# A change to a kernel

A Trainium2 kernel in raw Bass. Each change is traced through the code before it is run; then its result is given, and at the end why.

## The inputs

From the reference program:

~~~python
D_MODEL = 1024
BATCH = 1
SEQ = 128
DEPTH = 2
DEC_BATCH = 1
DEC_SEQ = 512
PAST_LEN = 128
GRID_W = 64
N_BRANCH = 4
BR_W = 256
MLA_H = 4
MLA_NOPE = 64
MLA_ROPE = 32
MLA_V = 64
MLA_Q_LORA = 256
MLA_KV_LORA = 128
GDN_H = 4
GDN_DK = 64
GDN_DV = 64
GDN_CHUNK = 64
SHORT_K = 3
HY_W = 256
HY_BANDS = 16
HY_EMB = 1 + 2 * HY_BANDS
HY_FH = 64
HY_SLOW_DECAY = math.log(1e-2) / 1.5
HY_FAST_DECAY = math.log(1e-2) / 0.3
DA_H = 4
DA_DK = 32
DA_DV = 64
D_FF = 4 * D_MODEL
ROPE_BASE = 10000.0
Q_BLOCK = 128
EPS = 1e-6
IN_SPLITS = (MLA_Q_LORA, MLA_KV_LORA, MLA_ROPE,
             GDN_H * GDN_DK, GDN_H * GDN_DK, GDN_H * GDN_DV, GDN_H * GDN_DV, 2 * GDN_H, 2 * GDN_H,
             3 * HY_W,
             DA_H * 2 * DA_DK, DA_H * 2 * DA_DK, DA_H * DA_DV,
             N_BRANCH * D_MODEL)
kernel_name = 'hybrid_diffusion_prefix_trunk'
~~~

The reference program's inputs, by name, type and shape:

~~~text
x_prompt: float32 [1, 128, 1024]
x_sample: float32 [1, 512, 1024]
cache_mla_ckv: float32 [1, 2, 128, 128]
cache_mla_kpe: float32 [1, 2, 128, 32]
cache_diff_k: float32 [1, 2, 128, 4, 2, 32]
cache_diff_v: float32 [1, 2, 128, 4, 64]
state_gdn: float32 [1, 2, 2, 4, 64, 64]
c: float32 [1, 1024]
c_ctx: float32 [1024]
w_ada: float32 [2, 1024, 6144]
b_ada: float32 [2, 6144]
norm_mix_w: float32 [2, 1024]
norm_mlp_w: float32 [2, 1024]
w_in: float32 [2, 1024, 7088]
mla_q_norm_w: float32 [2, 256]
mla_w_uq: float32 [2, 256, 384]
mla_kv_norm_w: float32 [2, 128]
mla_w_ukv: float32 [2, 128, 512]
gdn_conv_w: float32 [2, 3, 768]
gdn_a_log: float32 [2, 2, 4]
gdn_dt_bias: float32 [2, 2, 4]
gdn_norm_w: float32 [2, 64]
hy_conv_w: float32 [2, 3, 768]
hy_conv_b: float32 [2, 768]
hy_f_w1: float32 [2, 33, 64]
hy_f_b1: float32 [2, 64]
hy_f_w2: float32 [2, 64, 64]
hy_f_b2: float32 [2, 64]
hy_f_w3: float32 [2, 64, 512]
hy_f_freq: float32 [2, 64]
hy_d: float32 [2, 256]
da_lq1: float32 [2, 32]
da_lk1: float32 [2, 32]
da_lq2: float32 [2, 32]
da_lk2: float32 [2, 32]
da_norm_w: float32 [2, 64]
w_branch: float32 [2, 4, 256, 1024]
w_out: float32 [2, 1024, 1024]
mlp_w1: float32 [2, 1024, 4096]
mlp_w2: float32 [2, 4096, 1024]
final_norm_w: float32 [1024]
~~~

## The kernel

This version passes the check below. Parts that the changes do not touch are left out, as marked.

~~~python
import math
from contextlib import ExitStack
import numpy as np
import concourse.bass as bass
from concourse import mybir
F32 = mybir.dt.float32
F32R = mybir.dt.float32r
ALU = mybir.AluOpType
ACT = mybir.ActivationFunctionType
AX = mybir.AxisListType
P = 128
D = 1024
KC = D // P
# ... lines 14 to 24 left out
RING = 4
N_EARLY, N_LATE = 16, 32
LANDING = (0, 6, 11, 14, 16)
N_ADA = N_EARLY + N_LATE
N_WIN, N_GATE, N_OUT = 24, 32, 8
GROUPS = 4
# ... lines 31 to 38 left out
N_BLOCKS = B_MLP + GROUPS * N_GROUP
PER_SLOT = N_BLOCKS // RING
def mlp_at(q):
    return B_MLP + q + (q + 2) // 4
def early_at(j):
    return B_MLP + 5 * j + 2
W_GATE, W_OUT, W_MLP = N_WIN, N_WIN + N_GATE, N_WIN + N_GATE + N_OUT
WHOLE = 2
GROUP_PAIRS = KC // 2
PAIRS = GROUPS * GROUP_PAIRS
N_HIGH = W_MLP + 2 * WHOLE + 7 * (PAIRS - WHOLE) + GROUPS * KC
N_LOW = W_MLP + 2 * WHOLE + GROUPS * KC
FIRST_HIGHS = ("S1", "S2", "S3", "A11", "A12", "A22", "S4")
NEXT_HIGHS = ("A11", "A22", "S1", "S2", "S3", "A12", "S4")
FIRST_LOWS = ("S1", "S3", "A11", "A12", "S2", "S4")
NEXT_LOWS = ("A11", "S1", "A12", "S3", "S2", "S4")
SUMS = ("S1", "S2", "S3", "S4")
def first_pair(g):
    return g * GROUP_PAIRS if g else WHOLE
def is_first(p):
    return p == first_pair(p // GROUP_PAIRS)
def order_of_highs():
    order = [(0, j) for j in range(2 * WHOLE)]
    for g in range(GROUPS):
        for p in range(first_pair(g), (g + 1) * GROUP_PAIRS):
            order += [(p, n) for n in (FIRST_HIGHS if is_first(p) else NEXT_HIGHS)]
        order += [(g, KC + m) for m in range(KC)]
    return {key: W_MLP + n + 1 for n, key in enumerate(order)}
# ... lines 67 to 97 left out
    def __init__(self, sem, per_layer, base=0, unit=1):
        self.sem, self.per_layer, self.base, self.unit = sem, per_layer, base, unit
    def nth(self, l, n):
        return self.sem, (l * self.per_layer + (self.base + n)) * self.unit
class Chain:
    def __init__(self, eng, sem, per_layer):
        self.eng, self.sem, self.per_layer, self.n, self.l = eng, sem, per_layer, 0, 0
    def link(self, ins):
        ins.then_inc(self.sem, 1)
        self.n += 1
        self.eng.wait_ge(self.sem, self.l * self.per_layer + self.n)
def trunk(nc, ins, outs, links):
    ctx = ExitStack()
    with ctx:
# ... lines 112 to 139 left out
            con = mixer.enter_context(nc.sbuf_tensor("con", [P, CON_W], F32))
# ... lines 141 to 284 left out
        block_done = signal("block_done", N_BLOCKS, RING + N_EARLY)
# ... lines 286 to 413 left out
        op_sum = signal("weight_quadrants_summed", 4 * (PAIRS - WHOLE))
        op_low_in = signal("quadrant_operand_low_ready", 6 * (PAIRS - WHOLE))
        prod_done = signal("quadrant_product_ps", 7 * (PAIRS - WHOLE))
        quad_in = signal("quadrant_sums_taken", 5 * (PAIRS - WHOLE))
        hid_relu = signal("hid_relu_and_first_products_kept", 2 * WHOLE + 4 * (PAIRS - WHOLE))
# ... lines 419 to 428 left out
        def pair_at(p):
            return mlp_at(2 * (p % GROUP_PAIRS)) + p // GROUP_PAIRS * N_GROUP
        def block_high(l, g, q):
            return w_high_in.nth(l, HIGH_AT[g, q])
        def low_no(g, q):
            before = (2 * WHOLE + KC + (g - 1) * KC) if g else 0
            return W_MLP + before + (q if q < 2 * WHOLE and g == 0 else q - KC + (0 if g else 2 * WHOLE)) + 1
        def block_low(l, g, q):
            return w_low_in.nth(l, low_no(g, q))
        def op_high(l, p, name):
            return w_high_in.nth(l, HIGH_AT[p, name])
        def op_low(l, p, name):
            if name == "A22":
                return block_done.nth(l, pair_at(p) + 2)
            lows = FIRST_LOWS if is_first(p) else NEXT_LOWS
            return op_low_in.nth(l, 6 * (p - WHOLE) + lows.index(name) + 1)
        def summed(l, p, name):
            return op_sum.nth(l, 4 * (p - WHOLE) + SUMS.index(name) + 1)
        def product_done(l, p, i):
            return prod_done.nth(l, 7 * (p - WHOLE) + i)
        def quadrant_in(l, p, i):
            return quad_in.nth(l, 5 * (p - WHOLE) + i)
        def relu_in(l, p, i):
            return hid_relu.nth(l, 2 * WHOLE + 4 * (p - WHOLE) + i)
        def whole_at(l, j):
            return block_done.nth(l, mlp_at(j) + 1)
        def second_at(l, g, m):
            return block_done.nth(l, mlp_at(KC + m) + g * N_GROUP + 1)
# ... lines 457 to 465 left out
        def op_slots(p, name):
            if name == "S1":
                return of_512(con_high[:, at_s1:at_s1 + 512]), of_512(con_high[:, at_s1 + 512:at_s1 + 1024])
            if name == "S2":
                return of_512(flow_high[:, 0:512]), of_512(flow_high[:, 512:1024])
            if name == "S3":
                return ring_low[:, 0:2, KC:KC + 2, :], ring_low[:, 2:4, KC:KC + 2, :]
            if name == "A22" and p % 2 == 0:
                at = at_t + KC * HALF
                return of_512(par_high[:, at:at + 512]), of_512(con_high[:, at_s1 + 1024:at_s1 + 1536])
            b, k = {"A11": (0, 0), "A12": (0, 4), "A22": (1, 0), "S4": (1, 4)}[name]
            return quad4(w_high[:, b, k:k + 4]), quad4(w_low[:, b, k:k + 4])
        def sum_slot(name):
            if name == "S1":
                return of_512(con[:, at_s1 + 512:at_s1 + 1024])
            if name == "S2":
                return of_512(arena[:, 2 * KC * T + 2 * T + 512:2 * KC * T + 2 * T + 1024])
            if name == "S3":
                return ring[:, 2:4, KC:KC + 2, :]
            at = 2 * KC * T + FLOW + 3 * KC * P + 4 * P
            return of_512(arena[:, at:at + 512])
        def raw_quadrant(p, name):
            j = (pair_at(p) + (name[1] == "2")) % RING
            k = 4 * (name[2] == "2")
            return quad4(ring[:, j, k:k + 4, :])
# ... lines 491 to 550 left out
        def _(sp):
            sp.dma_start(cond[:], ins["cond"]).then_inc(cond_in.sem, 16)
            sp.dma_start(con[:, 0:CON_FIRST], ins["const"][:, 0:CON_FIRST]).then_inc(const_in.sem, 16)
            sp.dma_start(x[:], ins["x"]).then_inc(x_in.sem, 16)
            def load(l, place, dram, at, subs, more=0):
                sp.wait_ge(block_done.sem, l * N_BLOCKS + more + (N_EARLY + place + 1))
# ... lines 557 to 563 left out
            for j in range(RING):
                n, m = LANDING[j], LANDING[j + 1]
                src = ins["w_early"][DEPTH - 1, n:m].rearrange("o p s -> p o s")
                dst = first_weights[:, n * KC:m * KC].rearrange("p (o s) m -> p o (s m)", s=KC)
                sp.dma_start(dst, src).then_inc(ring_in[j].sem, 16)
            for j in range(RING):
                sp.wait_ge(ring_in[j].sem, 16)
                src = ins["w_in"][0, j:j + 1].rearrange("o p (s m) -> p (o s) m", m=P)
                sp.dma_start(ring[:, j, 0:KC, :], src).then_inc(ring_in[j].sem, 16)
            for l in range(DEPTH):
                if l:
                    stream(l, 0, 0, N_WIN, ins["w_in"], KC)
                else:
                    stream(l, RING, RING, N_WIN - RING, ins["w_in"], KC)
                with sp.Fori(0, KC) as d:
                    for n in range(4):
                        load(l, B_GATE + 2 * n, ins["w_gate"], bass.ds(d * 4 + n, 1), 10, d * 8)
                        load(l, B_GATE + 2 * n + 1, ins["w_late"], bass.ds(d * 4 + n, 1), KC, d * 8)
                stream(l, B_OUT, 0, N_OUT, ins["w_out"], KC)
                with sp.Fori(0, GROUPS) as g:
                    for q in range(2 * KC):
                        load(l, mlp_at(q), ins["w_mlp"], bass.ds(g * (2 * KC) + q, 1), KC, g * N_GROUP)
                        if q % 4 == 1:
                            load(l, early_at(q // 4), ins["w_early"], bass.ds(g * RING + q // 4, 1), KC, g * N_GROUP)
# ... lines 588 to 592 left out
        def _(pool):
            g = nc.gpsimd
            pool.wait_ge(x_in.sem, 16)
            pool.dma_start(par[:, 0:PAR_FIRST], ins["par"][DEPTH - 1][:, 0:PAR_FIRST]).then_inc(params_in.sem, 16)
            held(pool, block_done.sem, RING + LANDING[-2])
            pool.dma_start(con[:, CON_FIRST:CON_W], ins["const"][:, CON_FIRST:CON_W]).then_inc(const_rest_in.sem, 16)
            pool.dma_start(par[:, PAR_FIRST:PAR_W], ins["par"][DEPTH - 1][:, PAR_FIRST:PAR_W])\
                .then_inc(const_rest_in.sem, 16)
            def low_part(l, n, slot, ready=None):
                pool.wait_ge(*(ready or w_high_in.nth(l, n + 1)))
                step = 2 if l == 0 and n < 2 else KC
                for k in range(0, KC, step):
                    last = g.tensor_tensor(w_low[:, n % 2, k:k + step], ring[:, slot, k:k + step, :],
                                           w_high[:, n % 2, k:k + step].bitcast(F32), ALU.subtract)
                last.then_inc(w_low_in.sem, 1)
            def projection_low(l, i):
                pool.wait_ge(*proj_high_in.nth(l, i + 1))
                at = 2 * i % RING
                g.tensor_tensor(ring_low[:, at, KC:KC + 2, :], ring[:, at, KC:KC + 2, :], w_proj[:].bitcast(F32), ALU.subtract)\
                    .then_inc(proj_low_in.sem, 1)
            for l in range(DEPTH):
                held(pool, *residual.nth(l, 0))
                held(pool, *block_done.nth(l, 0))
                pool.dma_start(zf, ins["dft"][0:33, at_z:DFT_W]).then_inc(z_in.sem, 16)
                pool.dma_start(dft[:, 0:at_z], ins["dft"][:, 0:at_z]).then_inc(dft_in.sem, 16)
                for n in range(2):
                    low_part(l, n, n)
                held(pool, *x_scaled.nth(l, KC))
                pool.dma_start(x_kept, x[:]).then_inc(x_out.sem, 16)
                for n in range(2, 8):
                    low_part(l, n, n % RING)
                for f in range(2):
                    pool.wait_ge(*sums_in.nth(l, f + 1))
                    g.tensor_tensor(hspec[:, f, 0], sums[:, f, :, 0], sums[:, f, :, 1], ALU.add)
                    g.tensor_tensor(hspec[:, f, 1], sums[:, f, :, 0], sums[:, f, :, 1], ALU.subtract)\
                        .then_inc(hspec_ready.sem, 1)
                for f in range(2):
                    pool.wait_ge(*v_steps.nth(l, 2 * f + 2))
                    g.tensor_tensor(yspec[f][:, 0], parts[:, f, 0], parts[:, f, 1], ALU.add)
                    g.tensor_tensor(yspec[f][:, 1], parts[:, f, 0], parts[:, f, 1], ALU.subtract)\
                        .then_inc(yspec_ready.sem, 1)
                for n in range(8, 14):
                    low_part(l, n, n % RING)
# ... lines 636 to 682 left out
                scan_keys(2)
                mask(4)
                scan_values(3)
                scan_keys(3)
                scan_values(4)
                pool.wait_ge(*o_ps.nth(l, 3))
                low_part(l, 14, 14 % RING)
                def store(name, src, complete, done):
                    held(pool, *complete)
                    dst = outs[name][bass.ds(l, 1)]
                    dst = dst.rearrange("o p c w -> p (o c) w") if name == "dk" else dst.rearrange("o p w -> p (o w)")
                    pool.dma_start(dst, src).then_inc(done.sem, 16)
                def pad(u):
                    _, hh, tt = FU[u]
                    if u >= 2:
                        held(pool, *s_ps.nth(l, U + 2 * (u - 1)))
                    for m in range(2):
                        g4 = hh * 2 + m
                        rows = slice(32 * (g4 % 4), 32 * (g4 % 4) + 32)
                        last = g.tensor_copy(q_pad[u % 2][rows, g4 % 4], d_q[rows, g4 // 4, tt * P:(tt + 1) * P])
                    last.then_inc(q_padded.sem, 1)
                pool.wait_ge(*o_ps.nth(l, 5))
                low_part(l, 15, 15 % RING)
                store("state", last_state.rearrange("p d q v -> p (d q v)"), scan_done.nth(l, 5), stored)
                low_part(l, 16, 16 % RING)
                low_part(l, 17, 17 % RING)
                held(pool, *gdn_done.nth(l, 1))
                for i in range(2):
                    last = g.memset(q_pad[i], 0.0)
                last.then_inc(q_padded.sem, 1)
                for n in range(18, N_WIN):
                    low_part(l, n, n % RING)
                store("ckv", m_ckv[:, T:KEYS], mla_n.nth(l, 2), stored)
                store("kpe", kpe[64:96, T:KEYS], mla_n.nth(l, 2), stored)
                store("dk", d_k[:, :, T:KEYS], dense_out.nth(l, 22), stored_kv)
                low_part(l, W_GATE, 0)
                store("dv", d_v[:, 5], dv_in.nth(l, 3), stored_kv)
                held(pool, *q_padded.nth(l, 0))
                held(pool, *d_rot_in.nth(l, 2))
                def gate_part(q):
                    i, c = divmod(q, 5)
                    if c == 2:
                        projection_low(l, i)
                        low_part(l, W_GATE + i + 1, 2 * (i + 1) % RING)
                def query_pad(u, q):
                    held(pool, *w_low_in.nth(l, W_GATE + (q + 2) // 5 + 1))
                    pad(u)
                    held(pool, *q_padded.nth(l, u + 1))
                gate_part(0)
                gate_part(1)
                for w in range(U):
                    for r in range(2):
                        for q in parts_ahead(3 * w + r):
                            gate_part(q)
                        if 0 <= 2 * w + r + 2 - U < U:
                            query_pad(2 * w + r + 2 - U, PLACES[3 * w + r + 1])
                    for q in parts_ahead(3 * w + 2):
                        gate_part(q)
                for i in range(N_FLOW, N_GATE):
                    if i + 1 < N_GATE:
                        low_part(l, W_GATE + i + 1, 2 * (i + 1) % RING)
                    projection_low(l, i)
                    d = i - (N_GATE - KC)
                    if d < 0:
                        continue
                    held(pool, *merged_ready.nth(l, d + 1))
                    if d:
                        held(pool, *x_back.nth(l, d))
                    pool.dma_start(x[:, d], x_kept[:, d]).then_inc(x_back.sem, 16)
                    if d + 1 == KC:
                        held(pool, *stored.nth(l, 3))
# ... lines 754 to 766 stand in the diff
            pool.wait_ge(params_in.sem, (2 * DEPTH - 1) * 16)
        @block.tensor
        def _(pe):
            mm = nc.tensor.matmul
            def split_part(out, par_, k, w_, x_, first=False, final=False):
                for s in range(2):
                    last = mm(out[:, s, 0:HALF], w_[:, par_, k, :], x_[:, k, s * HALF:(s + 1) * HALF], start=first,
                              stop=final)
                return last
            def split_tile(out, par_, k, x_high, x_low):
                for w_, x_ in ((w_high, x_high), (w_high, x_low), (w_low, x_high)):
                    for s in range(2):
                        last = mm(out[:, s, 0:HALF], w_[:, par_, k, :],
                                  x_[:, k, s * HALF:(s + 1) * HALF], start=k == 0 and x_ is x_high and w_ is w_high,
                                  stop=k == KC - 1 and w_ is w_low)
                return last
            def dense_split(out, par_, x_high, x_low, low_ready, ready=None):
                for k in range(KC):
                    if ready:
                        pe.wait_ge(*ready(k))
                    split_part(out, par_, k, w_high, x_high, k == 0)
                    split_part(out, par_, k, w_high, x_low)
                pe.wait_ge(*low_ready)
                for k in range(KC):
                    last = split_part(out, par_, k, w_low, x_high, False, k == KC - 1)
                last.then_inc(block_done.sem, 1)
            def landed(l, place, turns=0):
                j = place % RING
                pe.wait_ge(ring_in[j].sem, (l * PER_SLOT + turns + (1 + place // RING + 1)) * 16)
            def rows_of(out, tiles, j=0, of=1):
                at = 2 * (PACK - 1 - j)
                for k in range(KC):
                    last = mm(out[32 * (k % 4):32 * (k % 4) + 32], cond_pad[:, k, at:at + 32], tiles[:, k, :],
                              start=j == 0 and k < 4, stop=j == of - 1 and k >= 4, skip_group_check=True)
                return last
            def turn_rows(l, out, n, pack=1, more=0):
                pe.wait_ge(rows_in.sem, l * N_TURN + more + (n + 1))
                mm(out, rows_kept[:, n % 2], c_("sel")[:, 0:2 * pack], start=True, stop=True).then_inc(turned_ps.sem, 1)
            def first_norm_sum():
                pe.wait_ge(squares_in.sem, KC - 1)
                for a, b in SEGS:
                    last = mm(psD[:, 0, a:b], c_("ones"), h[:, KC - 1, a:b], start=True, stop=True)
                last.then_inc(sumsq_done.sem, 1)
            def norm_sum(l, at_end):
                pe.wait_ge(*squares_in.nth(l, (1 + at_end) * (KC - 2)))
                for a, b in SEGS:
                    mm(psD[:, 0, a:b], c_("ones"), h[:, KC - 2, a:b], start=True, stop=False)
                pe.wait_ge(*x_squared.nth(l, (2 + at_end) * KC))
                for a, b in SEGS:
                    last = mm(psD[:, 0, a:b], c_("ones"), h[:, KC - 1, a:b], start=False, stop=True)
                last.then_inc(sumsq_done.sem, 1)
            def filter_first(l):
                pe.wait_ge(const_rest_in.sem, 32)
                pe.wait_ge(*params_in.nth(l, 1))
                pe.wait_ge(*z_in.nth(l, 1))
                out = psA[0:64, 2:4, :].rearrange("p b n -> p (b n)")
                for a, b in SEGS:
                    last = mm(out[:, a:b], p_("w1", slice(0, 33)), zf[:, a:b], start=True, stop=True)
                last.then_inc(filt_ps.sem, 1)
            def first_blocks(l, which):
                n = W_MLP if which else 0
                for kk in range(0, KC, 2):
                    for b in range(2):
                        if kk == 0:
                            if which:
                                pe.wait_ge(*residual.nth(l, 7 + b))
                            pe.wait_ge(*w_low_in.nth(l, n + b + 1))
                        for k in (kk, kk + 1):
                            if b == 0:
                                pe.wait_ge(*h_high_in.nth(l, which * KC + k + 1))
                            split_part(dense_banks(b), b, k, w_high, h_high, k == 0)
                            split_part(dense_banks(b), b, k, w_low, h_high)
                for b in range(2):
# ... lines 840 to 845 left out
                    last.then_inc(block_done.sem, 1)
# ... lines 847 to 850 left out
            for _ in range(RING):
                pe.nop().then_inc(block_done.sem, 1)
# ... lines 853 to 952 left out
            def gdn(l):
# ... lines 954 to 1179 left out
                def projection_parts(a, b):
# ... lines 1181 to 1188 left out
                    if b == 3 * KC:
                        last.then_inc(block_done.sem, 1)
# ... lines 1191 to 1290 left out
            def projected(l, i, out):
# ... lines 1292 to 1302 left out
                last.then_inc(block_done.sem, 2)
# ... lines 1304 to 1496 left out
            def quadrant_pair(l, p, early=None):
                def product(i, out, name, b_high, b_low, fresh):
                    w_, rest = op_slots(p, name)
                    pe.wait_ge(*op_high(l, p, name))
# ... lines 1501 to 1511 left out
                def total(i):
                    if p == WHOLE:
# ... lines 1514 to 1516 left out
                g = p // GROUP_PAIRS
                if p == WHOLE:
                    pe.wait_ge(*hid_relu.nth(l, 2 * WHOLE - 1))
                elif is_first(p):
# ... lines 1521 to 1523 left out
                product(1, q_x, "A11", *part(0, 0), True)
                product(2, q_y, "S2", *total(2), True)
                if p == WHOLE:
                    pe.wait_ge(*hid_relu.nth(l, 2 * WHOLE))
                elif is_first(p):
# ... lines 1529 to 1531 left out
                product(3, q_q, "S1", *total(1), True)
                if not is_first(p):
                    pe.wait_ge(*quadrant_in(l, p - 1, 5))
                product(4, q_r, "S3", *total(3), True)
                if early is not None:
                    pe.wait_ge(*op_low(l, p, "A22"))
                    early()
                pe.wait_ge(*quadrant_in(l, p, 1))
                product(5, q_x, "A12", *part(1, 0), False)
                pe.wait_ge(*quadrant_in(l, p, 2))
                product(6, q_q, "S4", *part(1, 1), False)
                pe.wait_ge(*quadrant_in(l, p, 3))
                product(7, q_r, "A22", *total(4), False)
            def mlp_group(l, g):
                def early(j):
                    landed(l, early_at(j), g * (N_GROUP // RING))
                    rows_of(psA[:, 1, 0:P], ring[:, early_at(j) % RING], j, PACK).then_inc(block_done.sem, 1)
# ... lines 1549 to 1551 left out
                if g == 0:
                    first_blocks(l, 1)
                    early(0)
                    for j in range(2, 2 * WHOLE):
                        pe.wait_ge(*block_high(l, 0, j))
                        pe.wait_ge(*hid_relu.nth(l, j - 1))
                        dense_split(dense_banks(j % 2), j % 2, h_high, h_low, block_low(l, 0, j))
                for p in range(first_pair(g), (g + 1) * GROUP_PAIRS):
                    i = p % GROUP_PAIRS
                    quadrant_pair(l, p, (lambda: early(i // 2)) if i % 2 == 0 and (g or i) else None)
                last_pair = (g + 1) * GROUP_PAIRS - 1
                for m in range(KC):
                    pe.wait_ge(*block_high(l, g, KC + m))
# ... lines 1565 to 1578 left out
            for i in range(N_EARLY // RING):
                for j in range(RING):
# ... lines 1581 to 1583 left out
                    rows_of(psA[:, i, 0:P], first_weights[:, n * KC:(n + 1) * KC], j, PACK).then_inc(block_done.sem, 1)
# ... lines 1585 to 1607 left out
        def _(act):
            a = nc.scalar.activation
            chain = Chain(act, act_chain.sem, links[1])
            def evac(l, n, dst):
                act.wait_ge(*block_done.nth(l, n + 1))
                a(halves(dst), dense_banks(n % 2)[:, :, 0:HALF], ACT.Copy).then_inc(dense_out.sem, 1)
            def evac_apart(l, n, lat, ctx_):
                act.wait_ge(*block_done.nth(l, n + 1))
# ... lines 1616 to 1627 left out
            def high_part(l, place, n, turns=0, back=2):
                j = place % RING
                act.wait_ge(ring_in[j].sem, (l * PER_SLOT + turns + (1 + place // RING + 1)) * 16)
                act.wait_ge(block_done.sem, l * N_BLOCKS + turns * RING + (RING + N_EARLY + place - back + 1))
                a(w_high[:, n % 2], ring[:, j, 0:KC, :], ACT.Copy).then_inc(w_high_in.sem, 1)
            def projection_high(l, i):
                act.wait_ge(*block_done.nth(l, B_GATE + 2 * i))
# ... lines 1635 to 1695 left out
            def gdn(l):
# ... lines 1697 to 1732 left out
                def gate_in(c):
                    act.wait_ge(*block_done.nth(l, 12 + c + 1))
# ... lines 1735 to 1801 left out
                act.wait_ge(*block_done.nth(l, 15))
# ... lines 1803 to 1933 left out
            def mlp_high(l, q, g):
                if q in (KC, KC + 1):
                    act.wait_ge(*product_done(l, (g + 1) * GROUP_PAIRS - 1, 7 if q > KC else 5))
                    back = 1
                else:
                    back = 2 if q < 2 else mlp_at(q) - mlp_at(q - 2)
                high_part(l, mlp_at(q), W_MLP + q, g * (N_GROUP // RING), back)
            def operand_high(l, p, name):
                if name[0] == "S":
                    act.wait_ge(*summed(l, p, name))
                    src = sum_slot(name)
                else:
                    place = pair_at(p) + (name[1] == "2")
                    act.wait_ge(ring_in[place % RING].sem, (l * PER_SLOT + (1 + place // RING + 1)) * 16)
                    if not is_first(p):
                        act.wait_ge(*product_done(l, p - 1, 5 if name == "A12" else 1))
                    elif p == WHOLE:
                        act.wait_ge(*whole_at(l, 2))
                    else:
                        act.wait_ge(*second_at(l, p // GROUP_PAIRS - 1, 6))
                    src = raw_quadrant(p, name)
                a(op_slots(p, name)[0], src, ACT.Copy).then_inc(w_high_in.sem, 1)
# ... lines 1956 to 1979 left out
            def lower_half(l, p, following=None):
# ... lines 1981 to 1983 left out
                if following:
                    first_product(l, following)
# ... lines 1986 to 1988 left out
            def mlp_group(l, g):
                at_end = g == GROUPS - 1
                if g == 0:
                    for j in range(2 * WHOLE):
# ... lines 1993 to 2001 left out
                        for name in {1: FIRST_HIGHS[0:3], 2: FIRST_HIGHS[3:6], 3: FIRST_HIGHS[6:7]}.get(j, ()):
                            operand_high(l, WHOLE, name)
                        if j == 3:
                            total_high(4)
                for p in range(first_pair(g), (g + 1) * GROUP_PAIRS):
                    if not is_first(p):
# ... lines 2008 to 2011 left out
                    if (p + 1) % GROUP_PAIRS:
# ... lines 2013 to 2015 left out
                        operand_high(l, p + 1, "A12")
                        upper_right(l, p)
                        operand_high(l, p + 1, "S4")
# ... lines 2019 to 2024 left out
                for m in range(1, KC):
                    mlp_high(l, KC + m, g)
                    if at_end and m >= 2:
                        square(l, m - 2, 8 + g * 8 + m - 1)
                if at_end:
# ... lines 2030 to 2032 left out
                else:
                    for name in FIRST_HIGHS:
                        operand_high(l, first_pair(g + 1), name)
# ... lines 2036 to 2065 left out
        def _(dve):
# ... lines 2067 to 2094 left out
            def low_of_h(l, n, c):
                dve.wait_ge(*h_high_in.nth(l, n + 1))
                v.tensor_tensor(h_low[:, c], h[:, c], h_high[:, c].bitcast(F32), ALU.subtract)\
# ... lines 2098 to 2111 left out
            def sin_arg(l, n, src, bias, r):
# ... lines 2113 to 2115 left out
                link(v.tensor_scalar(sn[r], sn[r], ROUND, None, ALU.subtract))
# ... lines 2117 to 2122 left out
            def hyena(l):
# ... lines 2124 to 2126 left out
                def windowed(tiles):
                    for t in tiles:
# ... lines 2129 to 2133 left out
                        v.tensor_tensor(filt[:, t, 1], b, f, ALU.subtract).then_inc(filt_out.sem, 1)
# ... lines 2135 to 2152 left out
                for f in range(2):
                    dve.wait_ge(*v_odd_in.nth(l, f + 2))
                    v.tensor_tensor(vspec[:, 0], spectrum(f)[:, :, 0:256], v_odd[:, f], ALU.add)
                    last = v.tensor_tensor(vspec[:, 1], spectrum(f)[:, :, 0:256], v_odd[:, f], ALU.subtract)
# ... lines 2157 to 2164 left out
                    v.tensor_tensor(parts[:, f, :, 1], pr2[:, :, 1], pr2[:, :, 0], ALU.subtract).then_inc(v_steps.sem, 1)
# ... lines 2166 to 2174 left out
                v.tensor_tensor(yspec_c[:, 1], pr2[:, 1], pr2[:, 0], ALU.subtract)
# ... lines 2176 to 2181 left out
                v.tensor_tensor(ymid[0:1, 1], vmid_t[:, 256:512], vmid_t[:, 0:256], ALU.subtract)\
# ... lines 2183 to 2199 left out
            def gdn(l):
# ... lines 2201 to 2211 left out
                def softplus_1():
# ... lines 2213 to 2215 left out
                    link(v.tensor_scalar(f8("d"), f8("w"), 1.0, None, ALU.subtract))
# ... lines 2217 to 2229 left out
                def cumulated():
# ... lines 2231 to 2236 left out
                    v.tensor_tensor(f8("es"), psA[:, 1, 40:80], f8("gcol"), ALU.subtract).then_inc(cum_in.sem, 1)
# ... lines 2238 to 2276 left out
                def decay_args(s):
# ... lines 2278 to 2280 left out
                    for d in range(2):
                        last = v.tensor_tensor(decays[s % 4][:, d],
                                               pair_of(s)[:, d].rearrange("p (h j) -> p h j", h=H),
                                               small["gcol"][:, s, d].unsqueeze(2).to_broadcast([P, H, P]),
                                               ALU.subtract)
# ... lines 2286 to 2321 left out
                def inverse_less(s, k):
                    i = s % 2
                    if k:
                        dve.wait_ge(*xi_ps[i].nth(l, s // 2 * 5 + k))
                        v.tensor_tensor(xi[i], xi[i], of_units(psA[:, 2 * i, :]), ALU.subtract).then_inc(xi_in[i].sem, 1)
                    else:
                        dve.wait_ge(*wm_in[i].nth(l, s // 2 * 6 + 1))
                        v.tensor_tensor(xi[i], ident8, wm[i], ALU.subtract).then_inc(xi_in[i].sem, 1)
                def turned_less(s, k):
                    i = s % 2
                    dve.wait_ge(*xt_ps[i].nth(l, s // 2 * 7 + k + 1))
                    if k < 5:
                        v.tensor_tensor(xt[i], xt[i] if k else ident8, of_units(psA[:, 2 * i + 1, :]), ALU.subtract)\
# ... lines 2335 to 2340 left out
                    for r in range(2):
# ... lines 2342 to 2346 left out
                        else:
                            last = v.tensor_tensor(whole, xt[i][lanes], ps, ALU.subtract)
                    last.then_inc(xt_in[i].sem, 1)
                def right_side(s):
# ... lines 2351 to 2355 left out
                    v.tensor_tensor(rhs, bv, rhs, ALU.subtract).then_inc(rhs_ready.sem, 1)
# ... lines 2357 to 2475 left out
            def gate_part(l, q):
# ... lines 2477 to 2480 left out
                if c == 4:
                    dve.wait_ge(*block_done.nth(l, B_GATE + 2 * i + 2))
# ... lines 2483 to 2565 left out
            def split_branch(n):
                b = BRANCHES[n]
                link(v.tensor_copy(branch_high[n % 2], bout[:, b]))
                v.tensor_tensor(bout_low[:, b], bout[:, b], branch_high[n % 2].bitcast(F32), ALU.subtract)\
# ... lines 2570 to 2574 left out
            def mla(l):
# ... lines 2576 to 2608 left out
                link(v.tensor_tensor(lam_s[:, 70:71], lam_s[:, 69:70], lam_s[:, 68:69], ALU.subtract))
                link(v.tensor_tensor(lam_s[:, 71:72], lam_s[:, 70:71], p_("lamc")[:, 0:1], ALU.subtract))
# ... lines 2611 to 2618 left out
            def merge(l):
                for i in range(N_FLOW, N_GATE):
# ... lines 2621 to 2623 left out
                    dve.wait_ge(*block_done.nth(l, B_GATE + 2 * i + 2))
                    ps = aux_banks(b)[:, :, 0:HALF]
                    v.scalar_tensor_tensor(out=halves(mt), in0=halves(tg[:, b]), scalar=1.0, in1=ps, op0=ALU.add, op1=ALU.mult)\
                        .then_inc(proj_used.sem, 1)
                    dve.wait_ge(*proj_used.nth(l, i + 1))
                    link(v.tensor_tensor(x[:, d], x[:, d], mt, ALU.add))
                    if i < N_GATE - KC:
                        continue
                    link(v.tensor_copy(z_high[:, d], x[:, d]))
                    v.tensor_tensor(z_low[:, d], x[:, d], z_high[:, d].bitcast(F32), ALU.subtract)\
                        .then_inc(merged_ready.sem, 1)
                dve.wait_ge(*turned_ps.nth(l, N_LATE))
                TAIL = (N_GATE - N_FLOW) // 2
                for b, i0, n, step in ((1, 0, N_FLOW, 1), (1, N_FLOW, TAIL, 2), (0, N_FLOW + 1, TAIL, 2)):
                    rows = slice(16 + i0, 16 + i0 + (n - 1) * step + 1, step)
                    src = psD[:, b, 960 + 2 * i0:960 + 2 * (i0 + (n - 1) * step + 1)]
                    src = src.rearrange("p (j s) -> p j s", s=2)[:, 0:(n - 1) * step + 1:step]
                    last = v.tensor_tensor(mod[:, rows], src, p_("bada")[:, rows].unsqueeze(2).to_broadcast([P, n, 2]),
                                           ALU.add)
                link(last)
                v.tensor_scalar(gt_half[:], mod[:, 16:24], 0.5, None, ALU.mult)
                norm_scale(1, "nmlp").then_inc(mod_ready.sem, 1)
                dve.wait_ge(*mod_ready.nth(l, 2))
            def sum_squares(l, c, at_end):
                n = at_end * (KC - 2) + c
                dve.wait_ge(*x_squared.nth(l, (1 + at_end) * KC + c + 1))
                if c > 1:
                    dve.wait_ge(*squares_in.nth(l, n - 1))
                v.tensor_tensor(h[:, c], h[:, c], h[:, c - 1], ALU.add).then_inc(squares_in.sem, 1)
            def out_proj(l):
                for m in range(KC):
                    if m >= 2:
                        sum_squares(l, m - 1, 0)
                    dve.wait_ge(*block_done.nth(l, B_OUT + m + 1))
                    dve.wait_ge(*x_back.nth(l, m + 1))
                    add_residual(x[:, m], aux_banks(m % 2), gt_half[:, m]).then_inc(residual.sem, 1)
            def quadrant_totals(l):
                def total(i, a_, b_, after=None):
                    if after:
                        dve.wait_ge(*h_last.nth(l, 2 * KC + after))
                    v.tensor_tensor(t_sum(i), a_, b_, ALU.subtract).then_inc(h_last.sem, 1)
                def restore(to, r, c):
                    return v.tensor_tensor(restored(to), b_quadrant(h_high, r, c).bitcast(F32),
                                           b_quadrant(h_low, r, c).bitcast(F32), ALU.add)
                dve.wait_ge(*h_split.nth(l, 2 * KC))
                restore(0, 0, 0)
                link(restore(1, 0, 1))
                total(1, restored(1), restored(0))
                dve.wait_ge(*h_last.nth(l, 2 * KC + 1))
                link(restore(0, 1, 1))
                total(3, restored(0), restored(1))
                total(2, restored(0), t_sum(1))
                dve.wait_ge(*h_last.nth(l, 2 * KC + 2))
                link(restore(1, 1, 0))
                total(4, restored(1), t_sum(2), 3)
            def total_low(l, i):
                dve.wait_ge(*h_high_in.nth(l, 2 * KC + T_ORDER.index(i) + 1))
                v.tensor_tensor(t_low(i), t_sum(i), t_high(i).bitcast(F32), ALU.subtract).then_inc(h_split.sem, 1)
            def hidden_low(l, b):
                dve.wait_ge(*hid_high.nth(l, b + 1))
                v.tensor_tensor(z_low[:, b % KC], hid_sq[:, b % 2], z_high[:, b % KC].bitcast(F32), ALU.subtract)\
                    .then_inc(hid_ready.sem, 1)
            def weight_sum(l, p, name):
                a_, b_ = {"S1": ("A21", "A22"), "S2": ("S1", "A11"), "S3": ("A11", "A21"), "S4": ("A12", "S2")}[name]
                def operand(n):
                    return sum_slot(n) if n[0] == "S" else raw_quadrant(p, n)
                if name == "S1":
                    for place in (pair_at(p), pair_at(p) + 1):
                        dve.wait_ge(ring_in[place % RING].sem, (l * PER_SLOT + (1 + place // RING + 1)) * 16)
                else:
                    dve.wait_ge(*summed(l, p, SUMS[SUMS.index(name) - 1]))
                if not is_first(p):
                    dve.wait_ge(*product_done(l, p - 1, {"S1": 3, "S2": 2, "S3": 4, "S4": 6}[name]))
                elif name == "S4":
# ... lines 2698 to 2728 stand in the diff
                dve.wait_ge(*relu_in(l, p, 1))
                dve.wait_ge(*product_done(l, p, 2))
                v.tensor_tensor(lower[:, 0:HALF], upper[:, 0:HALF], q_y, ALU.add).then_inc(quad_in.sem, 1)
                dve.wait_ge(*quadrant_in(l, p, 1))
                dve.wait_ge(*product_done(l, p, 3))
                v.tensor_tensor(lower[:, HALF:T], lower[:, 0:HALF], q_q, ALU.add).then_inc(quad_in.sem, 1)
                add("S1", "S2")
                dve.wait_ge(*quadrant_in(l, p, 2))
# ... lines 2737 to 2750 stand in the diff
                    mlp_group(l, g, g == GROUPS - 1)
            def mlp_group(l, g, at_end):
                def keep_early(j):
                    dve.wait_ge(block_done.sem,
                                l * N_BLOCKS + g * N_GROUP + (RING + N_EARLY + early_at(j) + 1))
                    keep_rows(psA[:, 1, 0:P], N_LATE)
                if g == 0:
                    hidden_low(l, 0)
                    hidden_low(l, 1)
                    total_low(l, 2)
# ... lines 2761 to 2778 stand in the diff
                hidden_low(l, (g + 1) * KC - 1)
                for m in range(KC):
                    if at_end and m >= 2:
                        sum_squares(l, m - 1, 1)
                    following = first_pair(g + 1)
# ... lines 2784 to 2801 stand in the diff
            v.scalar_tensor_tensor(out=cond_t[:], in0=cond_t[:], scalar=1.0, in1=cond[:], op0=ALU.add, op1=ALU.mult)\
                .then_inc(first_rows_in.sem, 1)
            dve.wait_ge(first_rows_in.sem, 1)
            v.tensor_scalar(cond_pad[:, :, 2 * PACK - 2:2 * PACK], cond_t[:], 0.5, None, ALU.mult).then_inc(residual.sem, 1)
            for c in range(1, KC):
                dve.wait_ge(*x_squared.nth(0, c + 1))
                if c > 1:
                    dve.wait_ge(squares_in.sem, c - 1)
                v.tensor_tensor(h[:, c], h[:, c], h[:, c - 1], ALU.add).then_inc(squares_in.sem, 1)
            for i in range(N_EARLY // RING):
                dve.wait_ge(block_done.sem, RING + (i + 1) * RING)
                v.tensor_copy(first_rows[:, i * P:(i + 1) * P], psA[:, i, 0:P]).then_inc(first_rows_in.sem, 1)
                if i == 1:
                    dve.wait_ge(x_in.sem, 16)
                    dve.wait_ge(*rstd_ready.nth(0, 1))
                    scale_all()
            for l in range(DEPTH):
                chain.l, chain.n = l, 0
                dve.wait_ge(*residual.nth(l, 0))
                dve.wait_ge(*params_in.nth(l, 1))
                v.memset(stage[:, :, 0:1], 0.0)
                link(v.memset(stage[:, :, 1 + LAT:3 + LAT], 0.0))
                dve.wait_ge(*turned_ps.nth(l, 0))
                link(v.tensor_tensor(mod[:, 0:16], psA[:, 0, 0:32].rearrange("p (m s) -> p m s", s=2),
                                     p_("bada")[:, 0:16].unsqueeze(2).to_broadcast([P, 16, 2]), ALU.add))
                norm_scale(0, "nmix").then_inc(mod_ready.sem, 1)
                dve.wait_ge(*mod_ready.nth(l, 1))
                norm(l, 0)
                dve.wait_ge(const_rest_in.sem, 32)
                hyena(l)
                gdn(l)
                mla(l)
                attention(l)
                merge(l)
                out_proj(l)
                norm(l, 1)
                mlp(l)
                n_links = chain.n
            assert n_links == links[0], ("DVE_LINKS", n_links)
            norm(DEPTH, 0)
SPEC = {"const": (P, CON_W), "x": (P, KC, T), "cond": (P, KC, 2), "w_early": (DEPTH, N_EARLY, P, KC * P), "w_late": (DEPTH, N_LATE, P, KC * P),
        "w_in": (DEPTH, N_WIN, P, KC * P), "w_gate": (DEPTH, N_GATE, P, 10 * P), "w_out": (DEPTH, N_OUT, P, KC * P),
        "w_mlp": (DEPTH, GROUPS * 2 * KC, P, KC * P), "par": (DEPTH, P, PAR_W), "dft": (P, DFT_W)}
OUTS = {"y": (P, KC, T), "state": (DEPTH, P, 256), "ckv": (DEPTH, P, CTX), "kpe": (DEPTH, 32, CTX),
        "dk": (DEPTH, P, 2, CTX), "dv": (DEPTH, P, 256)}
def constants():
    con = np.zeros((P, CON_W), np.float32)
    def put(dst, table, name, value, rows=slice(0, P)):
        a, w = table[name]
        value = np.asarray(value, np.float64)
        dst[rows, a:a + w] = value.reshape(value.shape[0], w) if value.ndim > 1 else value
    i, j = np.meshgrid(np.arange(P), np.arange(P), indexing="ij")
    put(con, CON, "ident", i == j)
    put(con, CON, "ones", np.ones((P, P)))
    put(con, CON, "blk", i // 64 == j // 64)
    put(con, CON, "sel", (i % 32 == j)[:, 0:8])
    put(con, CON, "tri", np.stack([i <= j, i >= j], 1))
    put(con, CON, "maskt", np.stack([np.where(j >= i, 0.0, -1e30), np.where(j <= i, 0.0, -1e30)], 1))
    put(con, CON, "identc", (i % 64 == j)[:, 0:64])
    put(con, CON, "negidc", -1.0 * (i % 64 == j)[:, 0:64])
    lv = []
    for k in range(6):
        m = (i >> (k + 1) == j >> (k + 1)) & ((i >> k) & 1 == 1) & ((j >> k) & 1 == 0)
        lv.append(np.stack([np.tile(b[0:64, 0:64], (2, 1)) for b in (m, m.T)], 1))
    put(con, CON, "lvlc", np.stack(lv, 1))
    put(con, CON, "pick", (i % 32 == j)[:, 0:16])
    put(con, CON, "rot", i == np.where(j % 16 < 8, j + 8, j - 8))
    pos = np.arange(LAT)
    inv = 10000.0 ** (-(np.arange(P) % 8) / 8.0)
    ang = np.where((np.arange(P) % 32 < 16)[:, None], pos // GRID_W, pos % GRID_W) * inv[:, None]
    put(con, CON, "cos", np.cos(ang))
# ... lines 2873 to 2913 left out
    con, dft = constants()
# ... lines 2915 to 2980 left out
def build(nc):
    ins = {k: nc.dram_tensor(f"in_{k}", s, F32, kind="ExternalInput").ap() for k, s in SPEC.items()}
    outs = {k: nc.dram_tensor(f"out_{k}", s, F32, kind="ExternalOutput").ap() for k, s in OUTS.items()}
    trunk(nc, ins, outs, (DVE_LINKS, ACT_LINKS))
# ... lines 2985 to 2998 left out
~~~

## The check

Each version is built for the chip and then run in the instruction-level simulator with its race detector on. The run must end, and the outputs must be finite and agree with the reference within bounds. A version can fail by a data race, a semaphore race, a deadlock, NaN or inf, wrong values, a read of memory that it has not written, or a refusal by the build. The simulator fills memory that was never written with NaN and refuses most reads of bytes that still belong to an earlier tile. The race detector takes semaphore waits and drains, with what follows from them, as order. Queue order serves between TensorE's matmuls and transposes, except in the row-tile case below; on another engine it does not order a compute instruction's write after an earlier compute instruction's read, whatever the distance. It also counts as data races, when nothing orders them, two engines on one PSUM bank and 32-partition quadrant, reads included; two matmuls from different row tiles of one tiling mode into one bank and quadrant; and two Pool instructions in which different Q7 cores both read or both write the same 16 partitions, the cores being counted from each operand's start partition. A wait on an engine's compute instruction covers its earlier compute instructions. Most reads of SBUF or PSUM bytes last written under another tensor's name are refused, padding included.

## Change 1, to the kernel above

~~~diff
--- before.py
+++ after.py
@@ -754,13 +754,32 @@
                         held(pool, *stored_kv.nth(l, 2))
                 for m in range(N_OUT):
                     low_part(l, W_OUT + m, m % RING)
+                def operand_low(p, name):
+                    high, low = op_slots(p, name)
+                    pool.wait_ge(*op_high(l, p, name))
+                    if name == "S2":
+                        pool.wait_ge(*summed(l, p, "S4"))
+                    if name == "A22":
+                        pool.wait_ge(*block_done.nth(l, pair_at(p)))
+                    src = sum_slot(name) if name[0] == "S" else raw_quadrant(p, name)
+                    ins = g.tensor_tensor(low, src, high.bitcast(F32), ALU.subtract)
+                    if name == "A22":
+                        ins.then_inc(block_done.sem, 2)
+                    else:
+                        ins.then_inc(op_low_in.sem, 1)
                 def next_parameters():
                     held(pool, *product_done(l, PAIRS - 1, 7))
                     pool.dma_start(par[:], ins["par"][l]).then_inc(params_in.sem, 16)
                     pool.dma_start(con[:, reload], ins["const"][:, reload]).then_inc(params_in.sem, 16)
                 held(pool, *mod_ready.nth(l, 2))
                 for g_ in range(GROUPS):
-                    for j in (*range(0 if g_ else 2 * WHOLE), *range(KC, 2 * KC)):
+                    for j in range(0 if g_ else 2 * WHOLE):
+                        low_part(l, W_MLP + j, mlp_at(j) % RING, block_high(l, g_, j))
+                    for p in range(first_pair(g_), (g_ + 1) * GROUP_PAIRS):
+                        lows = FIRST_LOWS if is_first(p) else NEXT_LOWS
+                        for name in (*lows[0:5], "A22", lows[5]):
+                            operand_low(p, name)
+                    for j in range(KC, 2 * KC):
                         low_part(l, W_MLP + j, mlp_at(j) % RING, block_high(l, g_, j))
                         if l + 1 < DEPTH and g_ == GROUPS - 1 and j == KC:
                             next_parameters()
@@ -2698,31 +2717,14 @@
                     dve.wait_ge(*(second_at(l, p // GROUP_PAIRS - 1, 7) if p > WHOLE else whole_at(l, 2 * WHOLE - 1)))
                 v.tensor_tensor(operand(name), operand(a_), operand(b_), ALU.add if name == "S1" else ALU.subtract)\
                     .then_inc(op_sum.sem, 1)
-            def operand_low(l, p, name):
-                high, low = op_slots(p, name)
-                dve.wait_ge(*op_high(l, p, name))
-                if name == "S2":
-                    dve.wait_ge(*summed(l, p, "S4"))
-                if name == "A22":
-                    dve.wait_ge(*block_done.nth(l, pair_at(p)))
-                src = sum_slot(name) if name[0] == "S" else raw_quadrant(p, name)
-                ins = v.tensor_tensor(low, src, high.bitcast(F32), ALU.subtract)
-                if name == "A22":
-                    ins.then_inc(block_done.sem, 2)
-                else:
-                    ins.then_inc(op_low_in.sem, 1)
             def quadrant_pair(l, p):
                 upper, lower = hid_sq[:, 0], hid_sq[:, 1]
                 more = (p + 1) % GROUP_PAIRS
-                def prepare(*names):
-                    for n in names if more else ():
-                        operand_low(l, p + 1, n)
                 def add(*names):
                     for n in names if more else ():
                         weight_sum(l, p + 1, n)
                 if not is_first(p):
                     hidden_low(l, 2 * p - 2)
-                prepare("A11")
                 if not is_first(p):
                     hidden_low(l, 2 * p - 1)
                 dve.wait_ge(*hid_ready.nth(l, 2 * p))
@@ -2737,14 +2739,11 @@
                 dve.wait_ge(*product_done(l, p, 4))
                 v.tensor_tensor(lower[:, HALF:T], lower[:, HALF:T], q_r, ALU.add).then_inc(quad_in.sem, 1)
                 add("S3")
-                prepare("S1", "A12", "S3")
                 dve.wait_ge(*product_done(l, p, 6))
                 v.tensor_tensor(upper[:, HALF:T], lower[:, 0:HALF], q_q, ALU.add).then_inc(quad_in.sem, 1)
                 add("S4")
-                prepare("S2")
                 dve.wait_ge(*product_done(l, p, 7))
                 v.tensor_tensor(lower[:, 0:HALF], lower[:, 0:HALF], q_r, ALU.add).then_inc(quad_in.sem, 1)
-                prepare("A22", "S4")
             def mlp(l):
                 quadrant_totals(l)
                 for g in range(GROUPS):
@@ -2761,18 +2760,11 @@
                     total_low(l, 1)
                     for n in SUMS[0:3]:
                         weight_sum(l, WHOLE, n)
-                    operand_low(l, WHOLE, "S1")
-                    operand_low(l, WHOLE, "S3")
                     hidden_low(l, 2)
-                    operand_low(l, WHOLE, "A11")
-                    operand_low(l, WHOLE, "A12")
                     weight_sum(l, WHOLE, "S4")
-                    operand_low(l, WHOLE, "S2")
                     total_low(l, 3)
                     hidden_low(l, 3)
                     total_low(l, 4)
-                    operand_low(l, WHOLE, "A22")
-                    operand_low(l, WHOLE, "S4")
                 for p in range(first_pair(g), (g + 1) * GROUP_PAIRS):
                     quadrant_pair(l, p)
                 hidden_low(l, (g + 1) * KC - 2)
@@ -2784,18 +2776,12 @@
                     if m == KC - 1 and not at_end:
                         for n in SUMS[0:3]:
                             weight_sum(l, following, n)
-                        for n in FIRST_LOWS[0:4]:
-                            operand_low(l, following, n)
                         weight_sum(l, following, "S4")
-                        operand_low(l, following, "S2")
                     dve.wait_ge(*second_at(l, g, m))
                     dve.wait_ge(*residual.nth(l, g * KC + m + 1))
                     add_residual(x[:, m], dense_banks(m % 2), mod[:, 40 + m]).then_inc(residual.sem, 1)
                     if m == 5:
                         keep_early(PACK - 1)
-                if not at_end:
-                    operand_low(l, following, "A22")
-                    operand_low(l, following, "S4")
             v.memset(cond_pad[:], 0.0)
             v.memset(stage[:], 0.0)
             dve.wait_ge(g_tanh.sem, 1)
~~~

### Trace

1. Hunks in order.
 - Pool 754: adds `operand_low(p, name)` on `g.tensor_tensor`. It reads `sum_slot` or `raw_quadrant`, writes the low half of `op_slots`, and increments `op_low_in` by 1, or `block_done` by 2 for "A22". The `for j` loop is split into whole blocks, then the pairs' seven lows, then the second-layer blocks.
 - DVE 2698: drops `operand_low`, `prepare` and `prepare("A11")`.
 - DVE 2737: drops `prepare("S1", "A12", "S3")`, `prepare("S2")` and `prepare("A22", "S4")`.
 - DVE 2761: drops the seven first-pair calls for WHOLE.
 - DVE 2784: drops the first-pair calls for following groups.
 No shape, bank or slot changes. Only the engine and the place in program order change.

2. Legality. The new Pool operands are `con`, `arena`, `ring`, `w_low` and the slots of `op_slots`, named beside SBUF tensors; `projection_low` and `low_part` on Pool already write the same kinds of low slots from `ring` with `bitcast(F32)` and `ALU.subtract`. The Trainium skill's PSUM page bars GpSimd from PSUM; no PSUM tile is named here. This closes.

3. Counting of `op_low_in`. `op_low` expects 6·(p−WHOLE)+lows.index(name)+1. For p=2 Pool emits S1, S3, A11, A12, S2, (A22), S4, giving 1, 2, 3, 4, 5, then 6 for S4. For p=3 the NEXT order is A11, S1, A12, S3, S2, (A22), S4: 7 to 12. For p=15 the last value is 6·14=84 = `6 * (PAIRS - WHOLE)`. The counts agree.

4. Is `block_done` still ordered when Pool adds 2 for A22? Pool waits `block_done.nth(l, pair_at(p))`, so all earlier places are counted. PE's `early()` follows `pe.wait_ge(*op_low(l, p, "A22"))`, which is `pair_at(p) + 2`. The single increments therefore stay in sequence, and this closes.

5. May the ring be reloaded too early after A22? SP's load needs all reads of the pair's two ring slots finished. Pool's A11 and A12 lows precede A22 on the same engine. S2's low has waited `summed(l, p, "S4")`, so all four DVE sums are complete. ACT's A11, A12 and A22 copies were waited through `op_high`. The ring release is covered.

6. Are the low slots free of PE's previous products? For "A11", `operand_high` waits `product_done(l, p - 1, 1)` before `w_high_in`, and Pool waits that increment. For "S1", the sum waited `product_done(l, p - 1, 3)`, ACT waited the sum, and Pool waited ACT. The order follows transitively.

7. Deadlock. For p=2 Pool waits S1 high, S3 high, A11, A12, S2, then S4's sum. That sum waits `whole_at(l, 3)`, which needs whole blocks 0 to 3, whose lows Pool issued before the pairs. For p=3, S4's sum waits product 6 of p=2, whose operand S4 low is Pool's last step of p=2, already issued. No cycle appears in the printed lines.

8. In-place slots. S2's sum is `arena[:, 2 * KC * T + 2 * T + 512: ...]` and its low is `flow_high[:, 512:1024]`; the guard on `summed "S4"` exists because S4 = A12 − S2 still reads the sum that the low overwrites. S3's sum is `ring[:, 2:4, KC:KC + 2, :]` and its low `ring_low[:, 2:4, KC:KC + 2, :]`, the same indices. No later sum reads S3, since `weight_sum` lists S4 as ("A12", "S2"). S3 closes.

9. S1 has the same form: sum `con[:, at_s1 + 512:at_s1 + 1024]`, low `con_high[:, at_s1 + 512:at_s1 + 1024]`. The allocation of `con_high` is left out, but the matching name and column range, and the parallel ring/ring_low pair, read as a second view of `con`. S1's readers are ACT's high copy, Pool's low, and DVE's `"S2": ("S1", "A11")`, through `operand("S1") = sum_slot("S1")`. Does Pool's overwrite wait for that S2 subtraction?

10. Pool's waits before S1's low at p=2: `op_high(l, 2, "S1")`, the first entry of FIRST_HIGHS. ACT issues that copy after `summed(l, p, "S1")` alone, value 1 of `op_sum`. DVE's next instruction, S2, waits `summed` value 1 as well, then reads the S1 slot. So after value 1 there are two branches: DVE reads S1 for S2, and ACT copies then Pool writes the slot. Pool's earlier low parts depend on the whole blocks' highs, none of which follows S2. The only `summed` wait on Pool is for "S4", under `if name == "S2"`, and that comes four lows later.

11. In the old code DVE itself wrote S1's low after `for n in SUMS[0:3]: weight_sum(l, WHOLE, n)`; S3's sum waited `summed` S2, so the read had completed before the write. That order left with the removed block.

12. Other trips. At a group change ACT runs `for name in FIRST_HIGHS` with S1 first, and DVE runs S1, S2, S3; the same two branches arise for p=4, 8 and 12. For a NEXT pair such as p=3, the ACT calls around S1 are partly left out, so that case is not needed for the finding. The last pair p=15 is of this kind too.

13. Could timing hide it? The detector takes semaphore waits and what follows from them as order, and none links S2's read on DVE to Pool's write. S1 is summed in layer 0's first quadrant pair, so the conflict comes at the first use, before any wrong value reaches an output.

14. Weighing. Counts, ring release, product slots and progress all hold. The unordered pair is DVE's S2 reading `con[:, at_s1+512:at_s1+1024]` against Pool's in-place S1 low, certain on every schedule of waits at p=2. The forecast is a data race; the one reservation is the unseen definition of `con_high`.

Verdict before the run: it fails with a data race (chance of passing: 5 in 100).

### Result

The version failed with a data race.

~~~text
RaceCondition: Single-core race (core 0)
WRITE(con_reused) without proper synchronization with prior op READ(con) which is DVE instruction #855, but this WRITE is only synchronized with DVE instructions through #854.
Prior Instruction I-28826 : DVE TensorTensor wait:S[weight_quadrants_summed]>=1 out=[dt.float32@arena_set+12032:[[22016, 128], [1, 512]]] in=[dt.float32@con_set+906:[[3496, 128], [1, 512]], dt.float32@w_ring_set+1280:[[5120, 128], [1, 512]]] op=AluOpType.subtract  update:S[weight_quadrants_summed]++1
Current Instruction I-1432 :  PL TensorTensor wait:S[w_high_ready]>=69 out=[dt.float32r@con_reused_set+906:[[3496, 128], [1, 512]]] in=[dt.float32@con_set+906:[[3496, 128], [1, 512]], dt.float32@con_reused_set+394:[[3496, 128], [1, 512]]] op=AluOpType.subtract  update:S[quadrant_operand_low_ready]++1
~~~

## Trying a fix

Step 10 found this. DVE #855 is S2's subtraction, reading `con_set+906` after `weight_quadrants_summed` 1. I-1432 is Pool's S1 low at `con_reused_set+906`, waiting only `w_high_ready` 69 (64 + 4 + 1). Pool needs S2's sum before every S1 low; `operand_low` covers all pairs.

~~~diff
--- before.py
+++ after.py
@@ -758,4 +758,6 @@
                     high, low = op_slots(p, name)
                     pool.wait_ge(*op_high(l, p, name))
+                    if name == "S1":
+                        pool.wait_ge(*summed(l, p, "S2"))
                     if name == "S2":
                         pool.wait_ge(*summed(l, p, "S4"))
~~~

Pool's S1 low now follows completion of the DVE subtraction that reads the slot. S2's sum needs S1's sum and, for later pairs, products 2 and 3 of the pair before, whose lows Pool has already issued, so no cycle is seen. No count changes. S3 has no later DVE reader and S2 is already guarded. The remaining risk is a reader in left-out lines that relied on DVE's removed waits. Chance of passing: 87 in 100.

The patched version passed the check.

The run confirms that the wait on S2's sum removes the race and that no second fault shows in the check; the patched version was not run on a chip. It cures the fault with order that the data need. Pool's S1 low can no longer overlap DVE's S2 subtraction, and Pool's later lows queue behind that wait. The added waits of later pairs were not tested one by one. The products that the try names hold for the NEXT pairs only: for p=4, 8 and 12 `weight_sum` waits for no product before S1 or S2.

## Why change 1 failed

The rule is that an in-place write must follow every other read of the value that it overwrites. Two readers start from the same value of `op_sum`, and a wait for ACT's copy carries nothing about DVE's subtraction.

Before the change one engine did both. DVE wrote the S1 low after `weight_sum` S3, which waits for `summed` of S2. The same held at a group change, after `for n in SUMS[0:3]`, and in the NEXT pairs, where `prepare("S1", "A12", "S3")` followed `add("S3")`.

The Trainium architecture page says engines run in parallel and synchronize only through semaphores. On a chip Pool could overwrite columns that S2 is still reading, and S2 and S4 would be wrong.

The trace in hindsight. Step 10 decided it: `op_sum` value 1 opens two branches, and Pool's waits follow only ACT's.

Step 12 holds: p=4, 8 and 12 have the same two branches, and p=15 takes NEXT_HIGHS like p=3, the kind that the step leaves undecided because the ACT calls around S1 are partly left out.

Step 9 rested on the left-out definition of `con_high`; the message settles it by naming `con_reused` at the same columns as `con`. The patched version keeps every other wait of the new Pool code, so the doubts of steps 3 to 8 stay closed under the check.

To carry over. When an in-place write moves to another engine, list every other reader of the overwritten value and find, for each, a wait on the new engine that follows that reader; a wait on one reader's result does not cover a sibling reader on another engine released by the same semaphore value.
